# A change to a kernel

A Trainium2 kernel in Tile for eight cores. Each change is traced through the code before it is run; then its result is given, and at the end why.

## The inputs

From the reference program:

~~~python
D_MODEL = 1024
BATCH = 1
SEQ = 256
DEPTH = 2
CHUNK = 64
N_MIXERS = 2
LRU_WIDTH = D_MODEL
LRU_BLOCKS = 8
LRU_BLOCK = LRU_WIDTH // LRU_BLOCKS
CONV_WIDTH = 4
LRU_C = 8.0
FOX_HEADS = 16
FOX_HEAD_DIM = D_MODEL // FOX_HEADS
Q_BLOCK = 2 * CHUNK
D_FF = 7 * D_MODEL // 2
N_EXPERTS = 8
TOP_K = 2
RMS_EPS = 1e-6
N_LRU = (DEPTH + 1) // 2
N_FOX = DEPTH // 2
N_DENSE = (DEPTH + 1) // 2
N_MOE = DEPTH // 2
kernel_name = "hybrid_rglru_fox_moe_trunk"
_drawn_inputs = setup_float32
def setup_float32(seed: int = 0) -> dict:
    key = jax.random.key(0)
    ks = jax.random.split(key, 24)
    f32 = jnp.float32
    nrm = lambda k, shape, s: jax.random.normal(k, shape, f32) * s
    D = D_MODEL
    u = jax.random.uniform(ks[8], (N_LRU, LRU_WIDTH), f32, minval=0.9, maxval=0.999)
    a0 = u ** (1.0 / LRU_C)
    log_lambda = jnp.log(a0) - jnp.log1p(-a0)
    return {
        "x": nrm(ks[0], (BATCH, SEQ, D), 1.0),
        "norm_mix": 1.0 + nrm(ks[1], (DEPTH, D), 0.01),
        "norm_ffn": 1.0 + nrm(ks[2], (DEPTH, D), 0.01),
        "lru_w_in": nrm(ks[3], (N_LRU, D, 2 * LRU_WIDTH), D ** -0.5),
        "lru_conv_w": nrm(ks[4], (N_LRU, CONV_WIDTH, LRU_WIDTH), CONV_WIDTH ** -0.5),
        "lru_conv_b": nrm(ks[5], (N_LRU, LRU_WIDTH), 0.01),
        "lru_w_a": nrm(ks[6], (N_LRU, LRU_BLOCKS, LRU_BLOCK, LRU_BLOCK), LRU_BLOCK ** -0.5),
        "lru_b_a": nrm(ks[7], (N_LRU, LRU_WIDTH), 0.01),
        "lru_w_x": nrm(ks[9], (N_LRU, LRU_BLOCKS, LRU_BLOCK, LRU_BLOCK), LRU_BLOCK ** -0.5),
        "lru_b_x": nrm(ks[10], (N_LRU, LRU_WIDTH), 0.01),
        "lru_log_lambda": log_lambda,
        "lru_w_out": nrm(ks[11], (N_LRU, LRU_WIDTH, D), LRU_WIDTH ** -0.5),
        "fox_w_in": nrm(ks[12], (N_FOX, D, 4 * D + FOX_HEADS), D ** -0.5),
        "fox_b_f": jax.random.uniform(ks[13], (N_FOX, FOX_HEADS), f32, minval=1.0, maxval=6.0),
        "fox_q_gain": 1.0 + nrm(ks[14], (N_FOX, FOX_HEAD_DIM), 0.01),
        "fox_k_gain": 1.0 + nrm(ks[15], (N_FOX, FOX_HEAD_DIM), 0.01),
        "fox_w_out": nrm(ks[16], (N_FOX, D, D), D ** -0.5),
        "ffn_w_gate": nrm(ks[17], (N_DENSE, D, D_FF), D ** -0.5),
        "ffn_w_up": nrm(ks[18], (N_DENSE, D, D_FF), D ** -0.5),
        "ffn_w_down": nrm(ks[19], (N_DENSE, D_FF, D), D_FF ** -0.5),
        "moe_router": nrm(ks[20], (N_MOE, D, N_EXPERTS), D ** -0.5),
        "moe_w_gate": nrm(ks[21], (N_MOE, N_EXPERTS, D, D_FF), D ** -0.5),
        "moe_w_up": nrm(ks[22], (N_MOE, N_EXPERTS, D, D_FF), D ** -0.5),
        "moe_w_down": nrm(ks[23], (N_MOE, N_EXPERTS, D_FF, D), D_FF ** -0.5),
    }
def setup_float32(seed=0):
    import zlib
    import numpy as np
    out = dict(_drawn_inputs(seed))
    spreads = {}
    factors = {'lru_b_a': 8.0, 'lru_b_x': 4.031, 'fox_q_gain': 4.012, 'fox_k_gain': 4.042}
    for name, (base, spread) in spreads.items():
        noise = np.random.default_rng([zlib.crc32(name.encode()), seed]).standard_normal(out[name].shape)
        drawn = base * np.exp(spread * noise) if base else spread * noise
        out[name] = __import__('jax').numpy.asarray(drawn.astype(out[name].dtype))
    for name, factor in factors.items():
        out[name] = (out[name] * factor).astype(out[name].dtype)
    return out
def setup_inputs():
    return {k: jnp.asarray(v).astype(jnp.bfloat16) for k, v in setup_float32(0).items()}
~~~

## The kernel

This version passes the check below. Parts that the changes do not touch are left out, as marked.

~~~python
from concourse import mybir
from concourse.masks import make_identity
import concourse.bass as bass
import concourse.dve_ops as dve_ops
BF = mybir.dt.bfloat16
F32 = mybir.dt.float32
HF = mybir.dt.float16
ACTF = mybir.ActivationFunctionType
ALU = mybir.AluOpType
AX = mybir.AxisListType
ALLC = ("core_a", "core_b", "hbm")
G = [list(range(8))]
EPS = 1e-6
NEG = -1.0e30
def input_shard_spec():
    return {
        "norm_ffn": (None, ALLC),
        "lru_conv_w": (None, None, ALLC),
        "lru_conv_b": (None, ALLC),
        "lru_w_a": (None, ALLC, None, None),
        "lru_b_a": (None, ALLC),
        "lru_w_x": (None, ALLC, None, None),
# ... lines 23 to 34 left out
def kernel(tc, ins, outs):
    nc = tc.nc
    S, D, FF, E = 256, 1024, 448, 8
    FT, FP = 4, 112
    bulk_dmas = []
    def bulk(out, in_, depth=4):
        i = nc.sync.dma_start(out=out, in_=in_)
        if len(bulk_dmas) >= depth:
            tc.add_manual_dep(i.ins, bulk_dmas[-depth].ins.name,
                              mybir.DependencyInfo(mybir.DependencyClass.Sync, mybir.DependencyReason.DATA),
                              reason="keep the DMA queue short")
        bulk_dmas.append(i)
        return i
# ... lines 48 to 53 left out
    ):
# ... lines 55 to 61 left out
        NOSYNC = mybir.DependencyInfo(mybir.DependencyClass.NoSync, mybir.DependencyReason.DATA)
        def act(*args, **kw):
            i = nc.scalar.activation(*args, **kw)
            if act_state["pending"] is not None:
                tc.add_manual_dep(i.ins, act_state["pending"].ins.name, NOSYNC, reason="table set")
                act_state["pending"] = None
            act_state["last"] = i
            return i
        def table(name):
            p = nc.scalar.preload_act_table_set(name)
            if act_state["last"] is not None:
                tc.add_manual_dep(p.ins, act_state["last"].ins.name, NOSYNC, reason="table set")
            act_state["pending"] = p
        def order(first, second):
            tc.add_manual_dep(second.ins, first.ins.name, NOSYNC, reason="order on one engine")
        LNEXP = "natural_log_exp_and_others"
        table(LNEXP)
        class ap:
            @staticmethod
            def tile(shape, dt, name, tag=None):
                n = mybir.dt.size(dt)
                for d in shape[1:]:
                    n *= d
                if n <= 512 or name.endswith("_r") or name == "x0s" or name == "dgc":
                    return ap0.tile(shape, dt, name=name, tag=tag or name)
                if n <= 1056:
                    return p1k.tile(shape, dt, name=name, tag="t1k")
                if n <= 2048:
                    return p2k.tile(shape, dt, name=name, tag="t2k")
                return p4k.tile(shape, dt, name=name, tag="t4k")
        def bank(name, dt=F32, n=512):
            return pp.tile([128, n], dt, name=name, tag="b")
        one128 = cp.tile([128, 128], BF, name="one128")
        nc.vector.memset(one128[:], 1.0)
        ident = cp.tile([128, 128], BF, name="ident")
        make_identity(nc, ident[:])
        xt = ap.tile([128, 2, D], BF, name="xt")
        prm0 = ap0.tile([16, 128], BF, name="prm0")
        prma = ap0.tile([5, 128], BF, name="prma")
        prmb = ap0.tile([4, 128], BF, name="prmb")
        prm2 = ap0.tile([4, 128], BF, name="prm2")
        lam = ap0.tile([128, 1], BF, name="lam")
# ... lines 104 to 110 left out
        nc.gpsimd.dma_start(out=prma[4:5, :], in_=ins["lru_conv_b"][:, :])
        w_in = wp.tile([128, 8, 2, 128], BF, name="w_in")
        for j in (1, 0):
            for hk in range(2):
                nc.sync.dma_start(
                    out=w_in[:, hk * 4 : hk * 4 + 4, j, :],
                    in_=ins["lru_w_in"][0][:, bass.ds(pid * 128 + j * D, 128)].rearrange("(k p) c -> p k c", p=128)[:, hk * 4 : hk * 4 + 4])
        nc.gpsimd.dma_start(out=prmb[0:2, :], in_=ins["norm_ffn"][:, :])
        for r, nm in ((2, "lru_b_a"), (3, "lru_b_x")):
            nc.gpsimd.dma_start(out=prmb[r : r + 1, :], in_=ins[nm][:, :])
        w_a = wp.tile([128, 2, 128], BF, name="w_a")
        nc.sync.dma_start(out=w_a[:, 0, :], in_=ins["lru_w_a"][0, 0])
        nc.sync.dma_start(out=w_a[:, 1, :], in_=ins["lru_w_x"][0, 0])
        wo1 = wp.tile([128, 8, 128], BF, name="wo1")
        for hk in range(2):
            bulk(wo1[:, hk * 4 : hk * 4 + 4], ins["lru_w_out"][0].rearrange("(k p) c -> p k c", p=128)[:, hk * 4 : hk * 4 + 4])
        nc.sync.dma_start(out=prm2[0:1, :], in_=ins["norm_mix"][1:2, bass.ds(pid * 128, 128)])
        bf2 = ap0.tile([128, 2], BF, name="bf2")
        nc.sync.dma_start(out=bf2[:], in_=ins["fox_b_f"][:, bass.ds(pid * 2, 2)].broadcast_to([128, 2]))
        wf16 = ap0.tile([128, 16], BF, name="wf16")
        nc.sync.dma_start(out=wf16[:], in_=ins["fox_w_in"][0][bass.ds(pid * 128, 128), 4 * D : 4 * D + 16])
        wf = fp.tile([128, 8, 2, FF], BF, name="wf")
        for a, nm in ((0, "ffn_w_gate"), (1, "ffn_w_up")):
            for hk in range(4):
                bulk(wf[:, hk * 2 : hk * 2 + 2, a, :],
                     ins[nm][0].rearrange("(k p) f -> p k f", p=128)[:, hk * 2 : hk * 2 + 2, :])
        wfd = fp.tile([FP, FT, D], BF, name="wfd")
        for hk in range(4):
            bulk(wfd[:, hk, :], ins["ffn_w_down"][0][hk * FP : hk * FP + FP, :])
        for r, nm in ((1, "fox_q_gain"), (2, "fox_k_gain")):
            for h in range(2):
                nc.gpsimd.dma_start(out=prm2[r : r + 1, h * 64 : h * 64 + 64], in_=ins[nm][:, :])
        wqkg = wp.tile([128, 8, 3, 128], BF, name="wqkg")
        wvf = wp.tile([128, 8, 128], BF, name="wvf")
        fw = ins["fox_w_in"][0]
        for j, blk in ((0, 0), (1, 1), (2, 3)):
            for hk in range(2):
                bulk(wqkg[:, hk * 4 : hk * 4 + 4, j, :],
                     fw[:, bass.ds(pid * 128 + blk * D, 128)].rearrange("(k p) c -> p k c", p=128)[:, hk * 4 : hk * 4 + 4])
        for hk in range(2):
            bulk(wvf[:, hk * 4 : hk * 4 + 4, 0:128],
                 fw[:, bass.ds(pid * 128 + 2 * D, 128)].rearrange("(k p) c -> p k c", p=128)[:, hk * 4 : hk * 4 + 4])
        wo2 = wp.tile([128, 8, 128], BF, name="wo2")
        for hk in range(2):
            bulk(wo2[:, hk * 4 : hk * 4 + 4], ins["fox_w_out"][0].rearrange("(k p) c -> p k c", p=128)[:, hk * 4 : hk * 4 + 4])
        wr = ap0.tile([128, E], BF, name="wr")
        nc.gpsimd.dma_start(out=wr[:], in_=ins["moe_router"][0])
        gbc = ap0.tile([128, 128], BF, name="gbc")
        bones = ap0.tile([128, 128], F32, name="bones")
        nc.vector.memset(bones[:], 0.0)
        for h in range(2):
            nc.vector.memset(bones[h * 64 : h * 64 + 64, h * 64 : h * 64 + 64], 1.0 / 64)
        ucum = ap0.tile([128, 2, S], BF, name="ucum")
        nc.gpsimd.memset(ucum[:], -1.0)
        for n in range(2):
            nc.gpsimd.affine_select(out=ucum[:, n, :], in_=ucum[:, n, :], pattern=[[1, S]], compare_op=ALU.is_ge,
                                    fill=0.0, base=-128 * n, channel_multiplier=-1)
        cmask = ap0.tile([128, 128], BF, name="cmask")
        nc.gpsimd.memset(cmask[:], 0.0)
        nc.gpsimd.affine_select(out=cmask[:], in_=cmask[:], pattern=[[-1, 128]], compare_op=ALU.is_ge,
                                fill=NEG, base=0, channel_multiplier=1)
        ustr = cp.tile([128, 128], BF, name="ustr")
        nc.gpsimd.memset(ustr[:], 1.0)
        nc.gpsimd.affine_select(out=ustr[:], in_=ustr[:], pattern=[[1, 128]], compare_op=ALU.is_gt,
                                fill=0.0, base=0, channel_multiplier=-1)
        iot = cp.tile([128, 512], HF, name="iot")
        nc.gpsimd.iota(iot[:], pattern=[[1, 512]], base=0, channel_multiplier=0, allow_small_or_imprecise_dtypes=True)
        ones1 = ap0.tile([128, 1], F32, name="ones1")
        nc.vector.memset(ones1[:], 1.0)
        identf = cp.tile([128, 128], F32, name="identf")
        idf_i = nc.vector.tensor_copy(identf[:], ident[:])
        epst = cp.tile([128, 1], F32, name="epst")
        nc.vector.memset(epst[:], EPS)
        tiny = ap0.tile([128, 1], F32, name="tiny")
        nc.vector.memset(tiny[:], 1e-30)
        WB = 2 * 7168 + 8192
        EXP = (1, 2, 3, 4, 5, 6, 7, 0)
        def load_expert(pool, e, off):
            w = pool.tile([128, 8, 2, FF], BF, name="wgu%d" % e, offset=off)
            wd = pool.tile([128, FT, D], BF, name="wd%d" % e, offset=off + 14336)
            for a, nm in ((0, "moe_w_gate"), (1, "moe_w_up")):
                for hk in range(4):
                    bulk(w[:, hk * 2 : hk * 2 + 2, a, :],
                         ins[nm][0, EXP[e]].rearrange("(k p) f -> p k f", p=128)[:, hk * 2 : hk * 2 + 2, :])
            if e < 4:
                nc.gpsimd.memset(wd[0:64, 3, :], 0.0)
            src = ins["moe_w_down"][0, EXP[e]]
            for hk in range(3):
                bulk(wd[:, hk, :], src[hk * 128 : hk * 128 + 128, :])
            bulk(wd[64:128, 3, :], src[384:448, :])
            return w, wd
        experts = [load_expert(ma, e, e * WB) for e in range(4)]
        def allgather(name, mine, small=None, parts=2):
            every = ap.tile([128, 8, S], mine.dtype, name=name)
            shared = [every[:]]
            if small is not None:
                sev = ap.tile([128, 8, parts], F32, name=name + "_ss")
                shared.append(sev[:])
            with tc.collective(replica_groups=G, shared_outs=shared, sems=len(shared)) as cc:
                inc = cc.remote_dma_broadcast_einops(every[:], mine, remote_sem=cc.sems[0], repeat="R p f -> S p R f")
                if small is not None:
                    how = dict(repeat="R p f -> S p R f") if parts == 2 else dict(rearrange="R p S f -> S p R f")
                    inc2 = cc.remote_dma_broadcast_einops(sev[:], small, remote_sem=cc.sems[1], **how)
                cc.wait_inc(cc.sems[0], inc, acquire=[every[:]])
                if small is not None:
                    cc.wait_inc(cc.sems[1], inc2, acquire=[sev[:]])
            if small is None:
                return every
            return every, sev
        def local_ss(xr, name, xg=None, wfc=None):
            sq = ap.tile([128, S], F32, name=name + "_sq")
            act(sq[:], xr, ACTF.Square)
            ps = bank(name + "_lss")
            for n in range(2):
                nc.tensor.matmul(ps[:, n : n + 1], lhsT=sq[:, n * 128 : n * 128 + 128], rhs=ones1[:], start=True, stop=True)
            if xg is None:
                o = ap.tile([128, 2], F32, name=name + "_lso")
                nc.vector.tensor_copy(o[:], ps[:, 0:2])
                return o
            pf = bank(name + "_pf")
            for n in range(2):
                nc.tensor.matmul(pf[:, n * 16 : n * 16 + 16], lhsT=xg[:, n * 128 : n * 128 + 128], rhs=wfc[:], start=True, stop=True)
            o = ap.tile([128, 8, 6], F32, name=name + "_lso")
            nc.vector.tensor_copy(o[:, :, 2:6].rearrange("p c (n h) -> p c n h", n=2),
                                  pf[:, 0:32].rearrange("p (n c h) -> p c n h", n=2, c=8))
            nc.vector.tensor_copy(o[:, :, 0:2], ps[:, 0:2].unsqueeze(1).broadcast_to([128, 8, 2]))
            return o
        def rstd(ss, name, after=None):
            rt = ap.tile([128, 2], F32, name=name + "_rt")
            ln = ap.tile([128, 2], F32, name=name + "_lnt")
            act(ln[:], ss, ACTF.Ln, bias=epst[:], scale=1.0 / D)
            act(rt[:], ln[:], ACTF.Exp, scale=-0.5)
            rb = ap.tile([128, 2, 128], F32, name=name + "_rb")
            i = nc.vector.tensor_copy(rb[:], rt[:].unsqueeze(2).broadcast_to([128, 2, 128]))
            if after is not None:
                order(after, i)
            return rt, rb
        def spread(rb, name):
            ps = bank(name + "_rsp")
            for n in range(2):
                nc.tensor.transpose(ps[:, n * 128 : n * 128 + 128], rb[:, n], identf[:])
            rs = ap.tile([128, S], F32, name=name + "_rs")
            nc.scalar.copy(rs[:], ps[:, 0:S])
            return rs
        def total(sev, name):
            ss = ap.tile([128, sev.shape[-1]], F32, name=name + "_sst")
            nc.vector.tensor_reduce(ss[:], sev[:].rearrange("p r n -> p n r"), AX.X, ALU.add)
            return ss[:]
        def finish(name, ps, resid, residg, g, wfc=None):
            xg = ap.tile([128, S], HF, name=name + "_g")
            nc.vector.scalar_tensor_tensor(xg[:], ps, g, residg[:], ALU.mult, ALU.add)
            xr = ap.tile([128, S], F32, name=name + "_r")
            nc.vector.tensor_tensor(xr[:], ps, resid[:], ALU.add)
            warm(bank(name + "_wm"), 6, xg[:])
            return xg, local_ss(xr[:], name, None if wfc is None else xg, wfc), xr
        def scaled(x, g, name):
            o = ap.tile([128, S], F32, name=name + "_r")
            nc.gpsimd.tensor_scalar(o[:], x[:], g, None, ALU.mult)
            return o
        def warm(b, n, src, w=None, after=None):
            for _ in range(n):
                i = nc.tensor.matmul(b[:, 0 : src.shape[-1]], lhsT=one128[:] if w is None else w, rhs=src, start=True, stop=True)
                if after is not None:
                    order(after, i)
        sp = ap.tile([128, 8], F32, name="sp")
        i0 = nc.vector.tensor_scalar(sp[:, 0:1], lam[:], -1.0, None, ALU.mult)
        nc.vector.tensor_scalar(sp[:, 1:2], sp[:, 0:1], 0.0, None, ALU.max)
        order(idf_i, i0)
        sp_i = nc.vector.scalar_tensor_tensor(sp[:, 2:3], sp[:, 0:1], -1.0, sp[:, 0:1], ALU.mult, ALU.min)
        ss0 = ap.tile([128, 2], F32, name="ss0")
        for n in range(2):
            junk = p2k.tile([128, D], BF, name="junk", tag="t2k")
            act(junk[:], xt[:, n], ACTF.Square, accum_out=ss0[:, n : n + 1])
        xT = ap.tile([128, 8, S], HF, name="xT")
        tp = [bank("tp%d" % n, BF, 1024) for n in range(2)]
        wm0 = bank("wm0")
        warm(wm0, 19, one128[:])
        pps = bank("pps", BF, 1024)
        nc.tensor.transpose(pps[:, 0:16], prm0[:], ident[0:16, 0:16])
        gm = ap.tile([128, 16], F32, name="gm")
# ... lines 291 to 296 left out
        def scale_x(n, k0, k1):
            return nc.vector.tensor_tensor(xT[:, k0:k1, n * 128 : n * 128 + 128],
                                           tp[n][:].rearrange("p (k t) -> p k t", k=8)[:, k0:k1, :],
                                           gm[:, k0:k1].unsqueeze(2).broadcast_to([128, k1 - k0, 128]), ALU.mult)
# ... lines 301 to 313 left out
        xbs = ap.tile([128, S], F32, name="xbs")
        xbs_i = act(xbs[:], xb[:, 0:S], ACTF.Copy)
        table("exp_and_others")
        pva = cp.tile([128, 6], F32, name="pva")
        nc.vector.tensor_copy(pva[:, 0:5], pps[:, 16:21])
        dgc = ap.tile([128, 4, 128], BF, name="dgc")
# ... lines 320 to 326 left out
        xpad = ap.tile([128, S + 4], HF, name="xpad", tag="xpad")
# ... lines 328 to 335 left out
        pv = cp.tile([128, 4], F32, name="pv")
        xcb = ap.tile([128, S], HF, name="xcb")
# ... lines 338 to 343 left out
        hb = ap.tile([128, 2], F32, name="hb")
# ... lines 345 to 350 left out
        yy = ap.tile([128, S], F32, name="yy")
        rsv = ap.tile([128, S], F32, name="rsv")
# ... lines 353 to 355 left out
        y2 = ap.tile([128, S], F32, name="y2")
# ... lines 357 to 359 left out
        th = ap.tile([128, 2, S], F32, name="th")
        for j in range(2):
            act(th[:, j], gp[:, j * S : j * S + S], ACTF.Tanh, bias=hb[:, j : j + 1], scale=0.5)
        tl = ap.tile([128, S], F32, name="tl")
        act(tl[:], th[:, 0], ACTF.Tanh, bias=psp4, scale=psp4)
        aa = ap.tile([128, S], F32, name="aa")
        act(aa[:], th[:, 0], ACTF.Exp, bias=nsp4, scale=nsp4)
        gy = ap.tile([128, S], F32, name="gy")
        act(gy[:], y2[:], ACTF.Tanh, scale=0.7978845608028654)
        table(LNEXP)
        gx = ap.tile([128, S], F32, name="gx")
        nc.vector.scalar_tensor_tensor(gx[:], th[:, 1], 1.0, xcb[:], ALU.add, ALU.mult)
        lv = ap.tile([128, S], F32, name="lv")
        nc.vector.tensor_tensor(lv[:], aa[:], aa[:], ALU.mult)
        nc.vector.scalar_tensor_tensor(lv[:], lv[:], 1.0, tl[:], ALU.add, ALU.mult)
        l1 = ap.tile([128, S], F32, name="l1")
        act(l1[:], lv[:], ACTF.Ln, bias=tiny[:])
        ml = ap.tile([128, S], F32, name="ml")
        ml_i = act(ml[:], l1[:], ACTF.Exp, scale=0.5)
        nc.vector.scalar_tensor_tensor(gy[:], gy[:], 1.0, yy[:], ALU.add, ALU.mult)
        bb = ap.tile([128, S], F32, name="bb")
# ... lines 381 to 384 left out
        hs = ap.tile([128, S], F32, name="hs")
        nc.vector.tensor_tensor_scan(hs[:], aa[:], bb[:], 0.0, ALU.mult, ALU.add)
        g1 = ap.tile([128, S], HF, name="g1")
        nc.vector.tensor_tensor(g1[:], hs[:], gy[:], ALU.mult)
        g1a = allgather("g1a", g1[:])
        x0s = ap.tile([128, S], F32, name="x0s")
# ... lines 391 to 393 left out
        x0g = ap.tile([128, S], F32, name="x0g_r")
        x0_i = act(x0g[:], x0s[:], ACTF.Copy, scale=g_ffn0)
        def out_proj(name, w, acts, resid, residg, g, src):
            ps = bank(name + "_ps")
            warm(ps, 10, src)
            for k in range(8):
                act_state["op"] = nc.tensor.matmul(ps[:, 0:S], lhsT=w[:, k, :], rhs=acts[:, k], start=(k == 0), stop=(k == 7))
            return finish(name, ps[:, 0:S], resid, residg, g)
# ... lines 402 to 405 left out
        pv2 = ap.tile([128, 4], F32, name="pv2")
        p2_i = nc.scalar.copy(pv2[:, 0:3], pps[:, 32:35])
        order(x0_i, p2_i)
        sel = ap0.tile([4, 128], BF, name="sel")
# ... lines 410 to 414 left out
        qg = ap.tile([128, 1], F32, name="qg")
# ... lines 416 to 430 left out
        af = ap.tile([FP, FT, S], HF, name="af")
        rs1b = rs1[0:FP].unsqueeze(1).broadcast_to([FP, 2, S])
        for hj in range(2):
            z = ap.tile([FP, 2, S], F32, name="z", tag="z%d" % hj)
            nc.vector.tensor_tensor(z[:], gps[hj][0:FP].rearrange("p (j t) -> p j t", j=2), rs1b, ALU.mult)
            sg = ap.tile([FP, 2, S], F32, name="sg", tag="sg%d" % hj)
# ... lines 437 to 439 left out
        def two_d(ap_):
            return ap_.rearrange("p (a t) -> p a t", a=2)
        def rs_partials(name, banks, resid, residg, g, wfc):
            snd = ap.tile([128, 8, S], HF, name=name + "_snd")
            for i, b in enumerate(banks):
                dst = snd[:, 2 * i : 2 * i + 2].rearrange("p a t -> p (a t)")
                if i % 2 == 0:
                    nc.vector.tensor_copy(dst, b[:])
                else:
                    nc.scalar.copy(dst, b[:])
            rcv = ap.tile([128, 8, S], HF, name=name + "_rcv")
# ... lines 451 to 470 left out
        wrf = ap0.tile([128, E], F32, name="wrf")
        nc.gpsimd.tensor_scalar(wrf[:], wr[:], g_ffn1, None, ALU.mult)
        qz = ap.tile([128, 2, S], HF, name="qz", tag="qz")
        nc.gpsimd.memset(qz[:], 0.0)
        vz = ap.tile([128, 2, 2, 128], HF, name="vz", tag="vz")
# ... lines 476 to 484 left out
        ev = ap.tile([128, 2], F32, name="ev")
        nc.vector.tensor_scalar(ev[:], ss2, EPS / D, EPS * EPS, ALU.mult, ALU.add)
        evb = ap.tile([128, 2, 128], BF, name="evb")
        nc.vector.tensor_copy(evb[:], ev[:].unsqueeze(2).broadcast_to([128, 2, 128]))
        rt, rb2 = rstd(ss2, "n2")
        fz = ap.tile([128, 2, 2], F32, name="fz")
        for n in range(2):
            nc.vector.scalar_tensor_tensor(fz[:, n], ssf[:, 2 + n * 2 : 4 + n * 2], rt[:, n : n + 1], bf2[:], ALU.mult, ALU.add)
        fa = ap.tile([128, 4], F32, name="fa")
        fzf = fz[:].rearrange("p a b -> p (a b)")
        nc.vector.scalar_tensor_tensor(fa[:], fzf, -1.0, fzf, ALU.mult, ALU.min)
        fe = ap.tile([128, 4], F32, name="fe")
        act(fe[:], fa[:], ACTF.Exp)
        fl = ap.tile([128, 4], F32, name="fl")
        act(fl[:], fe[:], ACTF.Ln, bias=1.0)
        lf = ap.tile([128, 4], F32, name="lf")
        nc.vector.scalar_tensor_tensor(lf[:], fzf, 0.0, fl[:], ALU.min, ALU.subtract)
        lfb = ap.tile([128, 4, 128], HF, name="lfb")
        nc.vector.tensor_copy(lfb[:], lf[:].unsqueeze(2).broadcast_to([128, 4, 128]))
        nrm = {}
        for nm, b in (("k", kp), ("q", qp)):
            sq_ = ap.tile([128, S], F32, name=nm + "sq")
# ... lines 507 to 513 left out
        for nm in ("k", "q"):
            ln_ = ap.tile([128, S], F32, name=nm + "ln")
            act(ln_[:], nrm[nm][:, 0:S], ACTF.Ln)
            rr[nm] = ap.tile([128, S], F32, name=nm + "rr")
# ... lines 518 to 528 left out
        kn = ap.tile([128, S], HF, name="kn")
        nc.vector.scalar_tensor_tensor(kn[:], kp[:, 0:S], pv2[:, 2:3], rr["k"][:], ALU.mult, ALU.mult)
        for h in range(2):
            r = slice(h * 64, h * 64 + 64)
            nc.vector.scalar_tensor_tensor(qz[r, h], qp[r, 0:S], qg[r], rr["q"][r], ALU.mult, ALU.mult)
        for qb in range(2):
# ... lines 535 to 549 left out
        pr = ap.tile([128, 2, 2, S], HF, name="pr")
        mx = ap.tile([128, 2, 2], F32, name="mx")
        sm = ap.tile([128, 2, 2], F32, name="sm")
        dg = ap.tile([128, 2, 2, 128], HF, name="dg")
# ... lines 554 to 563 left out
        gs = ap.tile([128, S], F32, name="gs")
        gs_i = nc.vector.tensor_tensor(gs[:], gT[:, 0:S], rs2[:], ALU.mult)
        for qb in range(2):
            rsm = ap.tile([128, 2], F32, name="rsm", tag="rsm%d" % qb)
# ... lines 568 to 570 left out
        gth = ap.tile([128, S], F32, name="gth")
        act(gth[:], gs[:], ACTF.Tanh, scale=0.5)
        pT = ap.tile([128, 6, 128], HF, name="pT")
        ptp = [bank("ptp0"), bank("ptp1")]
        slots = [(0, 0, 0), (0, 1, 0), (1, 0, 0), (1, 0, 1), (1, 1, 0), (1, 1, 1)]
        for i, (qb, h, kb) in enumerate(slots):
            b = ptp[0] if i < 2 else ptp[1]
            ii = i if i < 2 else i - 2
            nc.tensor.matmul(b[:, ii * 128 : ii * 128 + 128], lhsT=pr[:, qb, h, kb * 128 : kb * 128 + 128], rhs=dg[:, qb, h], start=True, stop=True)
        nc.vector.tensor_copy(pT[:, 0:2].rearrange("p a b -> p (a b)"), ptp[0][:, 0:256])
# ... lines 581 to 587 left out
        og = ap.tile([128, S], HF, name="og")
# ... lines 589 to 596 left out
        x3T = ap.tile([128, S], F32, name="x3T")
        nc.vector.tensor_tensor(x3T[:], psT[:, 0:S], x2s[:], ALU.add)
        sq3 = ap.tile([128, S], F32, name="sq3")
        act(sq3[:], x3T[:], ACTF.Square)
        lps, pst, sps = bank("lps"), bank("pst"), bank("sps")
        for n in range(2):
            t = slice(n * 128, n * 128 + 128)
            nc.tensor.matmul(lps[:, n * 8 : n * 8 + 8], lhsT=x3T[:, t], rhs=wrf[:], start=True, stop=True)
        for n in range(2):
            nc.tensor.transpose(pst[:, n * 128 : n * 128 + 128], x3T[:, n * 128 : n * 128 + 128], identf[:])
        for n in range(2):
            t = slice(n * 128, n * 128 + 128)
            nc.tensor.matmul(sps[:, n : n + 1], lhsT=sq3[:, t], rhs=ones1[:], start=True, stop=True)
        lsm = ap0.tile([128, 2, 8], F32, name="lsm")
        nc.vector.tensor_copy(lsm[:].rearrange("p n e -> p (n e)"), lps[:, 0:16])
        pstv = pst[:, 0:S].rearrange("p (n d) -> p n d", n=2)
        x3g = ap0.tile([128, 2, 128], BF, name="x3g")
        nc.vector.tensor_tensor(x3g[:], pstv, gbc[:].unsqueeze(1).broadcast_to([128, 2, 128]), ALU.mult)
        ssm = ap0.tile([128, 2], F32, name="ssm")
        nc.vector.tensor_copy(ssm[:], sps[:, 0:2])
        x3t = cp.tile([128, 2, 128], F32, name="x3t")
        nc.scalar.copy(x3t[:], pstv)
        x3a = cp.tile([128, 8, 2, 128], BF, name="x3a")
        l3a = cp.tile([128, 8, 2, 8], F32, name="l3a")
        s3a = cp.tile([128, 8, 2], F32, name="s3a")
        with tc.collective(replica_groups=G, shared_outs=[l3a[:], s3a[:], x3a[:]], sems=3) as cc:
# ... lines 623 to 627 left out
            cc.wait_inc(cc.sems[2], inc3, acquire=[x3a[:]])
        mbk = [bank("mb%d" % i) for i in range(8)]
        for i in (0, 1, 2, 3, 6, 7):
            nc.tensor.matmul(mbk[i][:], lhsT=ident[:], rhs=iot[:], start=True, stop=True)
        warm(mbk[1], 4, iot[:, 0:512])
        lgs = cp.tile([128, 2, 8], F32, name="lgs")
        nc.vector.tensor_reduce(lgs[:], l3a[:].rearrange("p r n c -> p n c r"), AX.X, ALU.add)
        m8 = cp.tile([128, 2, 8], F32, name="m8")
        i8 = cp.tile([128, 2, 8], mybir.dt.uint32, name="i8")
# ... lines 637 to 639 left out
        i8f = cp.tile([128, 2, 2], F32, name="i8f")
        nc.vector.tensor_copy(i8f[:], i8[:, :, 0:2])
        M12 = cp.tile([128, 2, 2, 8], F32, name="M12")
        nc.vector.tensor_tensor(M12[:].rearrange("p n s e -> p (n s) e"), iot[:, 0:8].unsqueeze(1).broadcast_to([128, 4, 8]),
                                i8f[:].rearrange("p n s -> p (n s)").unsqueeze(2).broadcast_to([128, 4, 8]), ALU.is_equal)
        M = cp.tile([128, 2, 8], BF, name="M")
        nc.vector.tensor_tensor(M[:], M12[:, :, 0], M12[:, :, 1], ALU.add)
        rps = mbk[5]
        nc.tensor.matmul(rps[:, 16:24], lhsT=one128[:], rhs=M[:, 0], start=True, stop=False)
        nc.tensor.matmul(rps[:, 16:24], lhsT=one128[:], rhs=M[:, 1], start=False, stop=True)
# ... lines 650 to 652 left out
        ss3 = cp.tile([128, 2], F32, name="ss3")
        nc.vector.tensor_reduce(ss3[:], s3a[:].rearrange("p r n -> p n r"), AX.X, ALU.add)
        lnt3 = cp.tile([128, 2], F32, name="lnt3")
        act(lnt3[:], ss3[:], ACTF.Ln, bias=epst[:], scale=1.0 / D)
        rt3 = cp.tile([128, 2], F32, name="rt3")
        act(rt3[:], lnt3[:], ACTF.Exp, scale=-0.5)
        dv = cp.tile([128, 2], F32, name="dv")
        th2 = cp.tile([128, 2], F32, name="th2")
# ... lines 661 to 664 left out
        no = cp.tile([128, 2, 8], F32, name="no")
        incl = cp.tile([128, 8], F32, name="incl")
        noi = cp.tile([1, 20], mybir.dt.int32, name="noi")
# ... lines 668 to 672 left out
        noi_i = nc.vector.tensor_copy(noi[:, 0:16], no[0:1].rearrange("p a b -> p (a b)"))
        warm(mbk[0], 5, iot[:, 0:512], after=rps_i)
        rk = cp.tile([128, 2, 8], F32, name="rk")
        rk_i = nc.vector.tensor_copy(rk[:].rearrange("p a b -> p (a b)"), rps[:, 0:16])
        order(noi_i, rk_i)
        rkp = cp.tile([128, 2, 8], F32, name="rkp")
        nc.vector.scalar_tensor_tensor(rkp[:], rk[:], 1000.0, M[:], ALU.add, ALU.mult)
        nc.vector.tensor_scalar(rkp[:], rkp[:], -1000.0, None, ALU.add)
        engs = {"t": nc.tensor, "v": nc.vector, "s": nc.scalar}
        raw = {}
        def load_regs(key):
            eng = engs[key]
            raw[key] = [eng.alloc_register("r%s%d" % (key, i)) for i in range(20)]
            return eng.load(raw[key], noi[0:1, 0:20])
        s1, s2 = {"t": {}, "v": {}, "s": {}}, {"v": {}, "s": {}}
        def set_shapes(key, quad):
            eng, rg = engs[key], raw[key]
            one, half, pair = rg[16], rg[17], rg[18]
            es = range(quad * 4, quad * 4 + 4)
            out = []
            if key != "t":
                for e in es:
                    s2[key][e] = eng.shape_register(8 + e)
                out.append(eng.move_shape([s2[key][e] for e in es], [[(one, rg[EXP[e]]), (half, pair), (one, one), (one, one)] for e in es]))
            if True:
                for e in es:
                    s1[key][e] = eng.shape_register(e)
                out.append(eng.move_shape([s1[key][e] for e in es], [[(one, rg[EXP[e]]), (one, one), (one, one), (one, one)] for e in es]))
            return out
        s3 = {}
        def set_pack_shape(key):
            eng, rg = engs[key], raw[key]
            s3[key] = eng.shape_register(16)
            eng.move_shape([s3[key]], [[(rg[16], rg[EXP[7]]), (rg[19], rg[18]), (rg[16], rg[16]), (rg[16], rg[16])]])
        def offset(key, e):
            return engs[key].snap(raw[key][8 + EXP[e]], min_val=0, max_val=512)
        load_regs("t")
        early.close()
        with tc.sbuf_pool(name="moeb", bufs=1, reuse_waits="tile") as mb:
            experts += [load_expert(mb, e, (e - 4) * WB) for e in range(4, 8)]
            ypk = ma.tile([128, 8, 768], BF, name="ypk", offset=0)
            Pes, hgs = [None] * 8, [None] * 8
            ams = [None] * 8
            BIG = 3.3895e38
            def onehot(e, after=None):
                Pe = cp.tile([128, 2, S], BF, name="Pe", tag="Pe%d" % (e % 2))
                for n in range(2):
                    o, i = Pe[:, n], iot[:, 0:S]
                    if e >= 2:
                        o, i = o.shape_from_register(s1["v"][e]), i.shape_from_register(s1["v"][e])
                    pe_i = nc.vector.tensor_scalar(o, i, rkp[:, n, EXP[e] : EXP[e] + 1], rt3[:, n : n + 1], ALU.is_equal, ALU.mult)
                    if after is not None:
                        order(after, pe_i)
                Pes[e] = Pe
                return pe_i
            def gather(e, part):
                if part == 0:
                    hgs[e] = cp.tile([128, 8, S], BF, name="hg", tag="hg%d" % (e % 2))
                hg = hgs[e]
                for i in (2 * part, 2 * part + 1):
                    b = mbk[i % 2]
                    for kk in range(2):
                        k = 2 * i + kk
                        for n in range(2):
                            g_i = nc.tensor.matmul(b[:, kk * S : kk * S + S].shape_from_register(s1["t"][e]), lhsT=x3a[:, k, n, :],
                                             rhs=Pes[e][:, n, :].shape_from_register(s1["t"][e]), start=(n == 0), stop=(n == 1))
                    dst = hg[:, 2 * i : 2 * i + 2]
                    if i % 2 == 0:
                        hg_i = nc.vector.tensor_copy(dst.shape_from_register(s2["v"][e]), two_d(b[:]).shape_from_register(s2["v"][e]))
                    else:
                        act(dst.shape_from_register(s2["s"][e]), two_d(b[:]).shape_from_register(s2["s"][e]), ACTF.Copy)
                return hg_i
            FO = (0, 128, 256, 320)
            def gate_up(e, hj):
                w = experts[e][0]
                if hj == 0:
                    ams[e] = cp.tile([128, FT, S], BF, name="am", tag="am%d" % (e % 2))
                am = ams[e]
                gpt, upt = mbk[2 + hj * 2], mbk[3 + hj * 2]
                for dst, a in ((gpt, 0), (upt, 1)):
                    for jj in range(2):
                        f0 = FO[hj * 2 + jj]
                        for k in range(8):
                            nc.tensor.matmul(dst[:, jj * S : jj * S + S].shape_from_register(s1["t"][e]), lhsT=w[:, k, a, f0 : f0 + 128],
                                             rhs=hgs[e][:, k, :].shape_from_register(s1["t"][e]), start=(k == 0), stop=(k == 7))
                sg = cp.tile([128, 2, S], BF, name="msg", tag="msg%d" % hj)
                act(sg[:].shape_from_register(s2["s"][e]), two_d(gpt[:]).shape_from_register(s2["s"][e]), ACTF.Silu)
                for jj in range(2):
                    nc.vector.custom_op(dve_ops.TENSOR_MUL_SAT, out=am[:, hj * 2 + jj].shape_from_register(s1["v"][e]),
                                        in0=upt[:, jj * S : jj * S + S].shape_from_register(s1["v"][e]),
                                        in1=sg[:, jj].shape_from_register(s1["v"][e]), s0=BIG, s1=-BIG)
            offs = {}
            def down(e, part):
                wd = experts[e][1]
                if part == 0:
                    offs[e] = (offset("v", e), offset("s", e))
                for i in (2 * part, 2 * part + 1):
                    b = mbk[(6 if e < 6 or part == 0 else 0) + i % 2]
                    for a in range(2):
                        dt = 2 * i + a
                        for j in range(FT):
                            nc.tensor.matmul(b[:, a * S : a * S + S].shape_from_register(s1["t"][e]), lhsT=wd[:, j, dt * 128 : dt * 128 + 128],
                                             rhs=ams[e][:, j, :].shape_from_register(s1["t"][e]), start=(j == 0), stop=(j == FT - 1))
                    pack(e, i, b)
            def down_last(e):
                wd = experts[e][1]
                bs = [mbk[i] for i in (6, 7, 2, 3)]
                for js in ((0, 1), (2,), (3,)):
                    for i in range(4):
                        for a in range(2):
                            dt = 2 * i + a
                            for j in js:
                                nc.tensor.matmul(bs[i][:, a * S : a * S + S].shape_from_register(s1["t"][e]),
                                                 lhsT=wd[:, j, dt * 128 : dt * 128 + 128],
                                                 rhs=ams[e][:, j, :].shape_from_register(s1["t"][e]),
                                                 start=(j == 0 and a == 0), stop=(j == FT - 1 and a == 1), skip_group_check=True)
                        if js[0] == 3:
                            dst, src = ypk[:, 2 * i : 2 * i + 2, 0:S], two_d(bs[i][:])
                            if i % 2 == 0:
                                nc.vector.tensor_copy(dst.shape_from_register(s3["v"]), src.shape_from_register(s2["v"][e]))
                            else:
                                act(dst.shape_from_register(s3["s"]), src.shape_from_register(s2["s"][e]), ACTF.Copy)
            def pack(e, i, b):
                if i % 2 == 0:
                    nc.vector.tensor_copy(ypk[:, 2 * i : 2 * i + 2, bass.ds(offs[e][0], S)], two_d(b[:]))
                else:
                    nc.scalar.copy(ypk[:, 2 * i : 2 * i + 2, bass.ds(offs[e][1], S)], two_d(b[:]))
            CT = cp.tile([128, 2, 512], BF, name="CT")
            ct2 = cp.tile([128, 512], BF, name="ct2", tag="ct2")
            x3hs = []
            C = cp.tile([128, 4, S], BF, name="C")
            def combine_weights(after):
                t21 = cp.tile([128, 2], F32, name="t21")
                t21_i = nc.vector.tensor_scalar(t21[:], th2[:], 1.0, None, ALU.add)
                w12 = cp.tile([128, 2, 2], F32, name="w12")
                nc.vector.reciprocal(w12[:, :, 0], t21[:])
                nc.vector.tensor_tensor(w12[:, :, 1], w12[:, :, 0], th2[:], ALU.mult)
                sl = cp.tile([128, 2, 8], F32, name="sl")
                order(after, t21_i)
                sl_i = nc.vector.tensor_tensor(sl[:], rk[:], no[:, 1:2].broadcast_to([128, 2, 8]), ALU.add)
                order(after, sl_i)
                slm = cp.tile([128, 2, 2, 8], F32, name="slm")
                nc.vector.tensor_tensor(slm[:], M12[:], sl[:].unsqueeze(2).broadcast_to([128, 2, 2, 8]), ALU.mult)
                s12 = cp.tile([128, 2, 2], F32, name="s12")
                nc.vector.tensor_reduce(s12[:], slm[:], AX.X, ALU.add)
                for n in range(2):
                    nc.gpsimd.tensor_scalar(CT[:, n], iot[:], s12[:, n, 0:1], w12[:, n, 0:1], ALU.is_equal, ALU.mult)
                    nc.gpsimd.tensor_scalar(ct2[:], iot[:], s12[:, n, 1:2], w12[:, n, 1:2], ALU.is_equal, ALU.mult)
                    ct_i = nc.gpsimd.tensor_tensor(CT[:, n], CT[:, n], ct2[:], ALU.add)
                x3h = cp.tile([128, 2, 2, 128], BF, name="x3h", tag="ct2")
                x3hs.append(x3h)
                order(ct_i, nc.gpsimd.tensor_copy(x3h[:, 0], x3t[:]))
                nc.gpsimd.tensor_tensor(x3h[:, 1], x3t[:], x3h[:, 0], ALU.subtract)
                for e in range(4, 8):
                    order(ct_i, nc.gpsimd.memset(experts[e][1][0:64, 3, :], 0.0))
            def combine_matrix():
                for i in range(2):
                    b = mbk[i]
                    for a in range(2):
                        for n in range(2):
                            sb = 2 * i + a
                            nc.tensor.matmul(b[:, a * S + n * 128 : a * S + n * 128 + 128], lhsT=CT[:, n, sb * 128 : sb * 128 + 128], rhs=ident[:],
                                             start=True, stop=True)
                    dst = C[:, 2 * i : 2 * i + 2].rearrange("p a b -> p (a b)")
                    if i == 0:
                        nc.vector.tensor_copy(dst, b[:])
                    else:
                        nc.scalar.copy(dst, b[:])
            pe0_i = onehot(0)
            order(pe0_i, load_regs("v"))
            load_regs("s")
            for quad in range(2):
                for key in ("t", "v", "s"):
                    set_shapes(key, quad)
            gather(0, 0)
            hg_i = gather(0, 1)
            pe1_i = onehot(1, after=hg_i)
            combine_weights(pe1_i)
            set_pack_shape("v")
            set_pack_shape("s")
            for e in range(8):
                if e == 0:
                    gate_up(e, 0)
                if e == 7:
                    combine_matrix()
                if e < 7:
                    gather(e + 1, 0)
                if e > 0:
                    gate_up(e, 0)
                if e > 0:
                    down(e - 1, 0)
                if e < 7:
                    gather(e + 1, 1)
                if e < 6:
                    onehot(e + 2)
                if e == 7:
                    down(6, 1)
                gate_up(e, 1)
                if 0 < e < 7:
                    down(e - 1, 1)
            rcv = [ma.tile([128, 8, 128], BF, name="rcv%d" % h, offset=WB + h * 2048) for h in range(4)]
            tsp, fps = [mbk[6], mbk[7], mbk[4], mbk[5]], [mbk[0], mbk[1]]
            with tc.collective(replica_groups=G, shared_outs=[t[:] for t in rcv], sems=4) as cc:
                incs = {}
                for h in (2, 3, 0, 1):
                    if h == 0:
                        down_last(7)
                    incs[h] = cc.remote_dma_broadcast_einops(rcv[h][:], ypk[:, :, h * 128 : h * 128 + 128], remote_sem=cc.sems[h],
                                                             rearrange="R p S f -> S p R f")
                for h in (2, 3, 0, 1):
                    cc.wait_inc(cc.sems[h], incs[h], acquire=[rcv[h][:]])
            tsb = cp.tile([128, 4, 128], BF, name="tsb", tag="msg0")
            def slot_sum(sb):
                b = tsp[sb][:, 0:128]
                for r in range(8):
                    i = nc.tensor.matmul(b, lhsT=rcv[sb][:, r, :], rhs=ident[:], start=(r == 0), stop=(r == 7))
                if sb % 2 == 0:
                    nc.scalar.copy(tsb[:, sb], b)
                else:
                    nc.vector.tensor_copy(tsb[:, sb], b)
                return i
            def to_tokens(sb, after=None):
                for n in range(2):
                    i = nc.tensor.matmul(fps[n][:, 0:128], lhsT=C[:, sb, n * 128 : n * 128 + 128], rhs=tsb[:, sb, :],
                                     start=False, stop=(sb == 1), skip_group_check=True)
                    if after is not None:
                        order(after, i)
            for n in range(2):
                for c in range(2):
                    nc.tensor.matmul(fps[n][:, 0:128], lhsT=ident[:], rhs=x3hs[0][:, c, n], start=(c == 0), stop=False, skip_group_check=True)
            slot_sum(2)
            slot_sum(3)
            to_tokens(2)
            i = slot_sum(0)
            to_tokens(3, after=i)
            slot_sum(1)
            to_tokens(0)
            to_tokens(1)
            yo = [cp.tile([128, 128], BF, name="yo%d" % n) for n in range(2)]
            nc.vector.tensor_copy(yo[0][:], fps[0][:, 0:128])
            nc.scalar.copy(yo[1][:], fps[1][:, 0:128])
            ya = [ma.tile([128, 8, 128], BF, name="ya%d" % n, offset=2 * WB + n * 2048) for n in range(2)]
            quarters = [(n, slice(h * 64, h * 64 + 64)) for n in range(2) for h in range(2)]
            with tc.collective(replica_groups=G, shared_outs=[ya[n][q] for n, q in quarters], sems=4) as cc:
                incs = [cc.remote_dma_broadcast_einops(ya[n][q], yo[n][q, :], remote_sem=sem, repeat="R p d -> S p R d")
                        for (n, q), sem in zip(quarters, cc.sems)]
                for (n, q), sem, inc in zip(quarters, cc.sems, incs):
                    cc.wait_inc(sem, inc, acquire=[ya[n][q]])
            for eng, n, q in ((nc.sync, 0, slice(0, 128)), (nc.scalar, 1, slice(0, 64)), (nc.sync, 1, slice(64, 128))):
                eng.dma_start(out=outs[0][0][n * 128 + q.start : n * 128 + q.stop, :], in_=ya[n][q].rearrange("p r d -> p (r d)"))
~~~

## The check

Each version is built for the chip and then run in the instruction-level simulator with its race detector on. The run must end, and the outputs must be finite and agree with the reference within bounds. A version can fail by a data race, a semaphore race, a deadlock, NaN or inf, wrong values, a read of memory that it has not written, or a refusal by the build. The simulator fills memory that was never written with NaN and refuses most reads of bytes that still belong to an earlier tile. Tile gives a tile its slot at its first write; tiles of one tag take their slots in the order in which the code first writes them, while other ready work may be reordered; a deadlock over slots is found when the kernel is built.

## Change 1, to the kernel above

~~~diff
--- before.py
+++ after.py
@@ -197,7 +197,9 @@
             src = ins["moe_w_down"][0, EXP[e]]
             for hk in range(3):
                 bulk(wd[:, hk, :], src[hk * 128 : hk * 128 + 128, :])
-            bulk(wd[64:128, 3, :], src[384:448, :])
+            for c in range(2 if e == 7 else 1):
+                cs = slice(c * 512, c * 512 + 512) if e == 7 else slice(0, D)
+                bulk(wd[64:128, 3, cs], src[384:448, cs])
             return w, wd
         experts = [load_expert(ma, e, e * WB) for e in range(4)]
         def allgather(name, mine, small=None, parts=2):
@@ -767,7 +769,7 @@
                 if part == 0:
                     offs[e] = (offset("v", e), offset("s", e))
                 for i in (2 * part, 2 * part + 1):
-                    b = mbk[(6 if e < 6 or part == 0 else 0) + i % 2]
+                    b = mbk[(6 if e < 6 or part == 0 else 4) + i % 2]
                     for a in range(2):
                         dt = 2 * i + a
                         for j in range(FT):
@@ -857,16 +859,17 @@
                     combine_matrix()
                 if e < 7:
                     gather(e + 1, 0)
+                if e == 7:
+                    down(6, 0)
+                    down(6, 1)
                 if e > 0:
                     gate_up(e, 0)
-                if e > 0:
+                if 0 < e < 7:
                     down(e - 1, 0)
                 if e < 7:
                     gather(e + 1, 1)
                 if e < 6:
                     onehot(e + 2)
-                if e == 7:
-                    down(6, 1)
                 gate_up(e, 1)
                 if 0 < e < 7:
                     down(e - 1, 1)
~~~

### Trace

1. Hunks in diff order.
 - `load_expert`: for `e == 7` the last down-weight load `wd[64:128, 3, ...]` becomes two DMAs of 512 columns. It touches `wd7`, `moe_w_down` and the `bulk` chain.
 - `down`: the bank base for `e >= 6` with `part == 1` goes from 0 to 4, so `down(6, 1)` uses `mbk[4]` and `mbk[5]`.
 - Main loop, `e == 7`: `down(6, 0)` and `down(6, 1)` both come after `combine_matrix()` and before `gate_up(7, 0)`. The old `down(6, 0)` and `down(6, 1)` places go away for this trip.

2. Split load: are all bytes still covered? For e = 7 the slices are 0:512 and 512:1024, which make up D = 1024. For the other experts `slice(0, D)` gives the old DMA. Source and destination are both [64, 512]. `bulk` counts one more entry, and `bulk_dmas[-depth]` is always an earlier DMA, so no cycle arises. Rows 0:64 of `wd7[:, 3]` still come from `nc.gpsimd.memset(experts[e][1][0:64, 3, :], 0.0)`. Closed.

3. Loop order at the ends. For e = 0, `gate_up(0, 0)`, `gather(1, 0)`, `gather(1, 1)`, `onehot(2)`, `gate_up(0, 1)` are as before. For e = 3, `gather(4, 0)`, `gate_up(3, 0)`, `down(2, 0)`, `gather(4, 1)`, `onehot(5)`, `gate_up(3, 1)`, `down(2, 1)` are as before. For e = 7 the order is `combine_matrix` (banks 0, 1), `down(6, 0)` (6, 7), `down(6, 1)` (4, 5), `gate_up(7, 0)` (2, 3), `gate_up(7, 1)` (4, 5). Each of `down(0..6)` still runs both parts once.

4. Are the operands of `down(6, ·)` ready, and do the moved accesses make a slot cycle? `ams[6]` is finished by `gate_up(6, 0)` and `gate_up(6, 1)` in trip 6, and `offs[6]` is set in part 0, before part 1 uses it. `ams[7]` takes tag `am1` after `ams[5]`, whose last reader `down(5, 1)` is in trip 6. No slot waits on a later instruction. Closed.

5. Do banks 4 and 5 race? `gate_up(6, 1)` writes them and its Silu and `TENSOR_MUL_SAT` read them; `down(6, 1)` overwrites them, `pack` reads, then `gate_up(7, 1)` overwrites. All go through the tiles `mbk[4]` and `mbk[5]`, so dependency tracking orders them. `ypk` packs of expert 5 precede those of expert 6 in code, with the same engine per `i`; the sends and `down_last(7)` come later. Closed by the tile accesses.

6. What does the pack read in its new bank? In `down` the matmul output is `b[:, a * S : a * S + S].shape_from_register(s1["t"][e])`, only as many columns as expert 6's slot has tokens. `pack` reads `two_d(b[:])` with no register shape: all 512 columns, 0:256 and 256:512. Who writes the tails?

7. For banks 0, 1, 6, 7 the closing line is `for i in (0, 1, 2, 3, 6, 7): nc.tensor.matmul(mbk[i][:], lhsT=ident[:], rhs=iot[:], ...)`: all 512 columns. That tuple has no 4 and no 5. In printed code, `mbk[5]` as `rps` receives columns 16:24, and its columns 0:16 are read into `rk`. Beyond that, both banks are written only by `gate_up(e, 1)`, again through `shape_from_register(s1["t"][e])`. `warm` goes to `mbk[0]` and `mbk[1]`; `slot_sum` comes later and covers 0:128.

8. How many columns have the gate_up writes reached? Over trips 0 to 6, each half holds the largest count among experts 0 to 6. There are 256 tokens with two choices over 8 experts, 512 in all, a mean of 64. Covering 0:256 would need one expert chosen by every token; random router weights do not give that. So columns near 255 and 511 remain unwritten by these tiles.

9. Could earlier contents serve? `mbk` are new tiles of tag `b`; their slots held earlier banks, whose bytes the simulator still counts as another tile's, and never-written bytes are NaN. Some lines between the fill and the loads are left out; the printed fill and uses show no full write of banks 4 and 5, and nothing is assumed of the rest.

10. Other reads of 4 and 5: Silu uses `s2["s"][e]` and the multiply `s1["v"][e]`, so those stay inside the written columns. Only the moved pack goes beyond.

11. Ranking: the one fault is `nc.vector.tensor_copy(ypk[...], two_d(b[:]))` at e = 6, i = 2 on `mbk[4]`, and its scalar twin at i = 3 on `mbk[5]`. It does not depend on schedule. The refusal of the read should come before any value is compared, even though later packs would overwrite part of the tail. Forecast: a read of unwritten or stale PSUM bytes.

Verdict before the run: it reads memory that it has not written, or goes out of bounds (chance of passing: 6 in 100).

### Result

The version read memory that it had not written, or went out of bounds.

~~~text
concourse.bass_interp.WorkerFailure: Worker process crashed during simulation: 1 (exit code 1), 2 (exit code 1), 3 (exit code 1), 4 (exit code 1), 5 (exit code 1), 6 (exit code 1), 7 (exit code 1), 8 (exit code 1)
Worker 1 raised RuntimeError: Attempt to read data for psum tensor mb4_970 (id: 47) accessed memory that's potentially conflicting with
- fu_517 (line 93, id: 16)
- pst_939 (line 93, id: 41)
~~~

## Trying a fix

Steps 7, 9 and 11 found it: mb4_970 is `mbk[4]`, and fu_517 and pst_939 are earlier tiles whose bytes the full-width pack meets. The moved base needs banks 4 and 5 filled like 0, 1, 6 and 7; the fill tuple supplies both and keeps the move.

~~~diff
--- before.py
+++ after.py
@@ -630,5 +630,5 @@
             cc.wait_inc(cc.sems[2], inc3, acquire=[x3a[:]])
         mbk = [bank("mb%d" % i) for i in range(8)]
-        for i in (0, 1, 2, 3, 6, 7):
+        for i in (0, 1, 2, 3, 6, 7, 5, 4):
             nc.tensor.matmul(mbk[i][:], lhsT=ident[:], rhs=iot[:], start=True, stop=True)
         warm(mbk[1], 4, iot[:, 0:512])
~~~

The fill writes all 512 columns of both banks with finite numbers, so both packs of expert 6 read written bytes, and the surplus columns are overwritten or not sent, as for other experts. The later `rps` matmuls start with `start=True`. Naming 5 before 4 keeps the printed order of first writes. The new risk is a left-out bank tile that needs the eighth slot before `gate_up(0, 1)`, which is unlikely. Chance of passing: 90 in 100.

The patched version passed the check.

The run confirms that filling banks 4 and 5 removes the refused read; no run tested either fill alone, and the patched version was not run on a chip. The patch removes the read that the check refuses and gives up no part of the change; it adds only the two fills, and the values sent on a chip are likely the same without them. "The later `rps` matmuls start with `start=True`" is too wide: the second for columns 16:24 has `start=False`. The eighth slot and unsent surplus rest on left-out lines. `pack` could perhaps instead read by register shape (not run).

## Why change 1 failed

The rule that decides the case is that most reads, this pack's among them, may not touch bytes that still belong to an earlier tile; it comes from the check's text and the message. Before the change, `down(6, 1)` packed from banks 0 and 1, which the fill loop had written whole, so a count-sized matmul left finite data of the same tile behind it.

On a chip PSUM keeps old data. Expert 6's tail likely lands at `ypk` columns from 512 on, while the sends stop at 512, so likely only the checker objects; the offset arithmetic is left out (not run).

The trace in hindsight. Steps 6 and 7 decided it. The message confirms the `mbk[4]` half and settles step 9's doubt about earlier contents. Step 11 is false at "later packs would overwrite part of the tail": `down(6, 1)` makes the last `pack` calls; after them only `down_last(7)` writes `ypk`, from column 0 through `s3`. Step 7's "written only by `gate_up(e, 1)`" leaves out the moved `down(6, 1)`, whose matmuls reach only the counted columns, as step 6 says. Steps 7 and 9 leaned partly on left-out lines, as step 9 says, and step 8 on random routing instead of a printed count. No message names the scalar twin on `mbk[5]`; the patched version fills that bank too.

To carry over. When a change moves a register-shaped matmul to another PSUM bank, check that a reader taking the whole bank finds every column written under that tile, here by the full-width fill loop that lists only some banks.
